# A change to a kernel

A Trainium2 kernel in raw Bass. Each change is traced through the code before it is run; then its result is given, and at the end why.

## The inputs

From the reference program:

~~~python
D_MODEL = 1024
BATCH = 1
SEQ = 512
DEPTH = 2
CHUNK = 64
CONV_W = 4
BR_W = 512
N_BRANCH = 3
DN_HEADS = 4
DN_DK = 128
DN_DV = 128
LRU_W = BR_W
LRU_BLOCKS = 8
LRU_BLK = LRU_W // LRU_BLOCKS
LRU_C = 8.0
LA_HEADS = 8
LA_HD = 64
LA_PAST = 8
LA_BAND = (LA_PAST + 1) * CHUNK
REL_CLIP = 128
MEM_LEN = 256
XA_HEADS = 4
XA_HD = D_MODEL // XA_HEADS
D_FF = 2816
ALPHA = (2 * DEPTH) ** 0.25
BETA = (8 * DEPTH) ** -0.25
LN_EPS = 1e-5
NORM_EPS = 1e-6
NEG_INF = -1e30
SPLITS = (DN_HEADS * DN_DK, DN_HEADS * DN_DK, DN_HEADS * DN_DV, DN_HEADS * DN_DV,
          DN_HEADS, DN_HEADS, LRU_W, LRU_W, LA_HEADS * LA_HD, LA_HEADS * LA_HD,
          LA_HEADS * LA_HD, N_BRANCH * D_MODEL)
N_IN = sum(SPLITS)
kernel_name = "hybrid_deltanet_rglru_chunkattn_deepnorm"
~~~

The reference program's inputs, by name, type and shape:

~~~text
x: float32 [1, 512, 1024]
mem: float32 [1, 256, 1024]
ln_g: float32 [2, 4, 1024]
ln_b: float32 [2, 4, 1024]
ffn_w12: float32 [2, 2, 1024, 5632]
ffn_w3: float32 [2, 2, 2816, 1024]
mix_w_in: float32 [2, 1024, 7688]
dn_conv_w: float32 [2, 4, 1536]
dn_a_log: float32 [2, 4]
dn_dt_bias: float32 [2, 4]
dn_norm_w: float32 [2, 128]
lru_conv_w: float32 [2, 4, 512]
lru_conv_b: float32 [2, 512]
lru_gate_w: float32 [2, 2, 8, 64, 64]
lru_gate_b: float32 [2, 2, 512]
lru_lambda: float32 [2, 512]
la_rel_bias: float32 [2, 8, 257]
w_branch: float32 [2, 3, 512, 1024]
mix_w_out: float32 [2, 1024, 1024]
xa_wq: float32 [2, 1024, 1024]
xa_wkv: float32 [2, 1024, 2048]
xa_wo: float32 [2, 1024, 1024]
~~~

## The kernel

This version passes the check below. Parts that the changes do not touch are left out, as marked.

~~~python
from contextlib import ExitStack
import numpy as np
import concourse.bass as bass
# ... lines 4 to 9 stand in the diff
P = 128
DEPTH = 2
SEQ = 512
# ... lines 13 to 19 left out
HA = 8
# ... lines 21 to 24 left out
HN = 4
CH = SEQ // P
# ... lines 27 to 34 left out
LEVELS = 7
# ... lines 36 to 44 left out
def mixer_tiles():
    tiles, unit = [], 0
    def add(kind, a, b, at=0, ends=True):
# ... lines 48 to 84 left out
FILL_LRU = 12
# ... lines 86 to 94 stand in the diff
FILL_END = PARTS_TO[INDEX["gate", 0, 1]]
def filled_before(h, step):
    at = DN_PE.index((h, step))
    return min(FILL_END, 4 * PARTS[0] + FILL_LRU + sum(parts_before(*x) for x in DN_PE[:at + 1]))
def parts_before(h, step):
    return FILL_AHEAD.get((h, step), FILL.get(step, 0) if (h, step) in CORE else 0)
# ... lines 101 to 112 left out
P_LCW = P_CW + HN * 12
P_LCB = P_LCW + KB * 4
# ... lines 115 to 124 left out
X_VALUES_OUT = 2
# ... lines 126 to 133 stand in the diff
def tokens(half):
# ... lines 135 to 159 left out
class StepSignal:
    def __init__(self, handle, steps, start=0):
        self.sem, self.steps, self.next, self.start = handle, steps, 0, start
# ... lines 163 to 168 left out
    def done(self, ins, *step):
        assert self.steps[self.next % len(self.steps)] == step, (step, self.steps[self.next % len(self.steps)])
        self.next += 1
        return ins.then_inc(self.sem, 1)
class Chain:
    def __init__(self, eng, handle):
        self.eng, self.sem, self.n = eng, handle, 0
    def link(self, ins):
        self.n += 1
        ins.then_inc(self.sem, 1)
        self.eng.wait_ge(self.sem, self.n)
def delta_steps(ahead, beside, core, tail, end):
    steps = [x for s in range(LEVELS) for x in beside(s, 0, -1)] + ahead(0)
    for h in range(HN):
        steps += core(h, lambda s: beside(s, h + 1, h - 1))
        steps += tail(h, ahead(h + 1))
    return steps + end(HN - 1)
def only(h, *steps):
    return [(h, x) for x in steps] if 0 <= h < HN else []
def pe_beside(s, n, p):
    return {1: only(n, "decay_rows"), 4: only(p, "rms_cols") + only(n, "norm_cols"), 5: only(n, "k_spread"),
            6: only(n, "q_spread")}.get(s, [])
# ... lines 191 to 203 stand in the diff
def act_tail(h, ahead):
    return only(h, "w") + only(h - 1, "y_hi") + ahead + only(h, "o", "o_sq")
# ... lines 206 to 230 stand in the diff
                  | {4 * p + 21 + n: ("g_arg", p, n) for p in range(KB) for n in range(2)}
# ... lines 232 to 237 left out
LRU_ACT += [(f"q{p}",) for p in range(KB)] + [(f"y_hi{p}",) for p in range(KB)]
# ... lines 239 to 245 stand in the diff
        def sb(name, shape, dt=F32, scope=ctx):
            return scope.enter_context(nc.sbuf_tensor(name, shape, dt))
# ... lines 248 to 250 left out
        raw = sb("raw", [P, SLOTS, UNIT])
# ... lines 252 to 257 stand in the diff
        y_sum = sb("y_sum", [P, SEQ])
# ... lines 259 to 270 left out
        with ExitStack() as mix:
# ... lines 272 to 301 left out
            with ExitStack() as dn:
                yah = sb("yah", [P, KB, SEQ], F32R, dn)
                yal = sb("yal", [P, KB, SEQ], F32R, dn)
                with ExitStack() as heads:
                    dt_ = sb("decay", [P, CH, P], F32, heads)
                    mt = sb("mt", [P, CH, P], F32, heads)
                    qk = sb("qk", [P, CH, P], F32, heads)
                    kg = sb("kg", [P, CH, P], F32, heads)
                    kd = sb("kd", [P, CH, P], F32, heads)
# ... lines 311 to 335 left out
        tt = tmp[3].rearrange("p (c m) -> p c m", c=CH)
# ... lines 337 to 345 stand in the diff
        ext_stored, bias_loaded, mem_loaded, out_stored = sem("ext_stored"), sem("bias_loaded"), sem("mem_loaded"), sem("out_stored")
# ... lines 347 to 372 left out
        turned, turned_out = Signal(sem("turned"), HA * CH), Signal(sem("turned_out"), HA * CH)
# ... lines 374 to 382 left out
        dn_pe, dn_act, dn_dve = (StepSignal(sem(n), steps) for n, steps in (("dn_pe", DN_PE), ("dn_act", DN_ACT), ("dn_dve", DN_DVE)))
# ... lines 384 to 392 left out
        aux = ctx.enter_context(nc.psum_tensor("aux", [P, 4, SEQ], F32))
        B4, B5, B6, B7 = (aux[:, n, :] for n in range(4))
# ... lines 395 to 404 left out
        def tiles(bank):
            bank = bank[:, :]
            return bank.rearrange("p (c m) -> p c m", c=CH)
# ... lines 408 to 413 left out
        def _(sp):
            x_rows = xT.rearrange("(k p) t -> p k t", p=P)
            for s in range(SLOTS):
                sp.dma_start(raw[:, s, :], stream[s]).then_inc(unit_loaded[s], 16)
                if 1 <= s < 3:
                    sp.dma_start(xf[:, :, tokens(s - 1)], x_rows[:, :, tokens(s - 1)]).then_inc(x_loaded[s - 1], 16)
            with sp.Fori(1, ROUNDS) as i:
                for s in range(SLOTS):
                    sp.wait_ge(unit_split, i * SLOTS + (s - SLOTS + 1))
                    sp.dma_start(raw[:, s, :], stream[i * SLOTS + s]).then_inc(unit_loaded[s], 16)
# ... lines 424 to 428 left out
            sp.wait_ge(out_stored, 2 * KD * 16)
# ... lines 430 to 435 stand in the diff
            pool.memset(eps_l2[:, :], 4 * NORM_EPS).then_inc(consts_set, 1)
            pool.memset(eps_0[:, :], 0.0).then_inc(consts_set, 1)
            pool.memset(rms_w[:, :], 4.0 / P).then_inc(consts_set, 1)
            def low(s):
                pool.tensor_tensor(wl[:, s, :], raw[:, s, :], wh[:, s, :].bitcast(F32), ALU.subtract).then_inc(unit_split, 1)
# ... lines 441 to 453 left out
            for l in range(DEPTH):
# ... lines 455 to 458 left out
                for odd in range(2):
                    pool.memset(aq[head_rows(1 - odd), :, odd, :], 0.0).then_inc(q_padded.sem, 1)
                    pool.wait_ge(q_padded.sem, q_padded.at(l, odd + 1))
# ... lines 462 to 467 left out
        def _(pe):
            def mm(out, w, x, start=True, stop=True):
                return pe.matmul(out, w, x, start=start, stop=stop, skip_group_check=True)
# ... lines 471 to 578 left out
            def split_tiles(l, name, norm, pieces):
                tiles_ = SPLIT[norm]
                for half in range(2):
                    steps = [(d, u, k, at, ready) for d in tiles_ for u, k, at, ready in pieces(d)]
# ... lines 583 to 640 left out
            def attention(l):
# ... lines 642 to 678 left out
                def turn(n):
# ... lines 680 to 725 left out
            def rg_lru(l):
                pe.wait_ge(lru_dve.sem, lru_dve.after(l, f"conv{KB - 1}"))
                pe.wait_ge(mix_par_loaded[0], l * 16 + 16)
                for p in range(KB):
                    if p >= 2:
                        pe.wait_ge(lru_dve.sem, lru_dve.after(l, f"xi{p - 2}"))
                    for g in range(2):
                        mm(aux[:, 2 * (p % 2) + g, :], gate_w[:, g, p, :], lc[:, p, :]).then_inc(lru_gates.sem, 1)
# ... lines 734 to 773 left out
            def delta(l):
                def dve(h, step):
                    pe.wait_ge(dn_dve.sem, dn_dve.after(l, h, step))
                def act(h, step):
                    pe.wait_ge(dn_act.sem, dn_act.after(l, h, step))
                def filled(h, step):
                    fill(l, parts_before(h, step))
# ... lines 781 to 793 left out
                def beside(s, n, p):
                    if s == 1 and n < HN:
                        if n:
                            dve(n - 1, "qk")
                        done(mm(B5, ident[0:HN, n:n + 1].broadcast_to([HN, P]), rows[0:HN, :]), n, "decay_rows")
                    if s == 4:
                        if n < HN:
                            filled(n, "norm_cols")
                            act(n, "exp_g")
                            dve(n, "decay_min")
                        else:
                            dve(n - 1, "qk")
                        if p >= 0:
                            squares_summed(p)
                        if n < HN:
                            act(n, "sq1")
                            columns(0, y_sum[:, :])
                            act(n, "sq0")
                            done(columns(1, sq_sum[:, :]), n, "norm_cols")
                    if s == 5 and n < HN:
                        dve(n - 1, "rate")
                        spread(n, 0, "k_spread")
                    if s == 6 and n < HN:
                        if p >= 0:
                            dve(p, "o_normed")
                        else:
                            dve(n, "k_normed")
                        spread(n, 1, "q_spread")
# ... lines 822 to 830 left out
                def keys_turned(n):
                    filled(n, "k_turned")
                    dve(n, "m")
# ... lines 834 to 843 stand in the diff
                    if h:
# ... lines 845 to 853 left out
                    for c in range(CH):
                        tok = slice(c * P, (c + 1) * P)
                        last = mm(tiles(B5)[:, c, :], dc[:, 1, tok], dc[:, 0, tok])
                    done(last, h, "kq")
                    filled(h, "inv0_turned")
# ... lines 859 to 866 stand in the diff
                            if h + 1 < HN:
                                dve(h + 1, "k_normed")
                            else:
# ... lines 870 to 898 stand in the diff
                    if h + 1 < HN:
                        dve(h + 1, "k_normed")
                        keys_by_keys(h + 1)
                    for c in range(CH):
# ... lines 903 to 918 left out
                        o = tiles(B5)[:, c, :]
# ... lines 920 to 929 stand in the diff
                for c in range(CH):
                    last = mm(B5[:, 2 * CH + c:2 * CH + c + 1], lr[:, HN - 1, c * P:(c + 1) * P], rms_w[:, :])
                dn_pe.done(last, HN - 1, "rms_cols")
                fill(l, parts_before(HN - 1, "o_spread"))
                pe.wait_ge(dn_dve.sem, dn_dve.after(l, HN, "rate"))
# ... lines 935 to 996 left out
            def cross_attention(l):
# ... lines 998 to 1009 left out
                def turn(n):
# ... lines 1011 to 1051 left out
                split_tiles(l, "x_out", 2, lambda d: [(UNIT0["x_out"] + d, k, k, None) for k in range(KD)])
            pe.sem_inc(att_out.sem, 1)
# ... lines 1054 to 1060 stand in the diff
                attention(l)
# ... lines 1062 to 1075 left out
        def _(act):
            chain = Chain(act, act_step)
            def fn(out, in_, func, **kw):
                return act.activation(out, in_, func, **kw)
            def tile_ready(l, name, n):
                act.wait_ge(acc_ready.sem, acc_ready.at(l, TILE0[name] + 1) + n)
            def ffn_inner(l, which):
                up = f"ffn_up{which}"
                with act.Fori(0, KF // 2) as i:
                    for m in range(2):
                        tile_ready(l, up, i * 4 + 2 * m)
                        act.wait_ge(freed_d.sem, freed_d.at(l, FREE_D[up] + 2 * m) + i * 4)
                        fn(tmp[0][:, :], acc[:, 2 * m, :], ACT.Tanh, scale=0.5).then_inc(silu_th.sem, 1)
                        act.wait_ge(freed_d.sem, freed_d.at(l, FREE_D[up] + 2 * m + 2) + i * 4)
                        fn(hh[:, i * 2 + m, :], tmp[2][:, :], ACT.Copy).then_inc(inner_hi.sem, 1)
# ... lines 1091 to 1135 left out
            def attention(l):
# ... lines 1137 to 1146 left out
                for t in range(CH):
                    tile_ready(l, "att_v", t)
                    fn(av[:, t, :], acc[:, t, :], ACT.Copy).then_inc(freed_a.sem, 1)
                act.wait_ge(lam_arg.sem, lam_arg.at(l, 1))
                fn(lam[:, 2, :], lam[:, 1, :], ACT.Exp, scale=-1.0).then_inc(lam_exp.sem, 1)
                act.wait_ge(cols_ready.sem, cols_ready.at(l, 1))
                fn(cols[:, 2, :, :], cols[:, 0, :, :], ACT.Exp).then_inc(cols_exp.sem, 1)
                for m in range(2):
                    act.wait_ge(bias_flipped.sem, bias_flipped.at(l, m + 3))
                    fn(bias[:, 2 * m + 4:2 * m + 6, :], aux[:, m + 2, :].rearrange("p (h k) -> p h k", h=2),
                       ACT.Copy).then_inc(bias_copied_late.sem, 1)
                def turned_copy(n):
                    h, i = divmod(n, CH)
                    act.wait_ge(turned.sem, turned.at(l, n + 1))
                    act.wait_ge(att_out.sem, att_out.at(l, h))
                    fn(pt[:, 0:i + 1, i * P:(i + 1) * P], tiles(aux[:, 2 + n % 2, :])[:, 0:i + 1, :],
                       ACT.Copy).then_inc(turned_out.sem, 1)
                def out_copy(h):
                    act.wait_ge(att_out.sem, att_out.at(l, h + 1))
                    r = head_rows(h)
                    fn(yc_h[r, h // 2, :], acc[r, h % 2, :], ACT.Copy).then_inc(yc_hi.sem, 1)
                for n in range(HA * CH):
# ... lines 1169 to 1171 left out
                    fn(s, s, ACT.Exp, bias=neg_max[:, n:n + 1], accum_out=row_sum[:, n:n + 1]).then_inc(exps.sem, 1)
# ... lines 1173 to 1181 left out
            def lru_beside(l, n):
                step, p = LRU_BESIDE_ACT.get(n, (None, None))
                if step == "x":
                    tile_ready(l, "lru_x", p)
                    fn(lx[:, p, :], acc[:, 2 + p % 2, :], ACT.Copy).then_inc(freed_a.sem, 1)
                elif step == "g_sq":
# ... lines 1188 to 1191 left out
                    fn(lg[:, p, :], acc[:, 2 + p % 2, :], ACT.Copy).then_inc(freed_a.sem, 1)
# ... lines 1193 to 1195 left out
            def rg_lru(l):
                def dve(step):
                    act.wait_ge(lru_dve.sem, lru_dve.after(l, step))
                def own(step):
                    act.wait_ge(lru_act.sem, lru_act.after(l, step))
# ... lines 1201 to 1226 left out
            def delta_rows(l):
                act.wait_ge(row_arg.sem, row_arg.at(l, 1))
                fn(tmp[1][0:HN, :], tmp[0][0:HN, :], ACT.Exp, scale=-1.0)
                fn(nea[0:HN, 0:1], par[0:HN, P_ALOG:P_ALOG + 1], ACT.Exp).then_inc(row_exp.sem, 1)
                fn(rows[32:32 + HN, :], B7[32:32 + HN, :], ACT.Tanh, scale=0.5).then_inc(beta_th.sem, 1)
            def mixer_tile(l, t):
                kind, a, b = MIXER[t][:3]
                tile_ready(l, "mixer", t)
                if kind == "proj":
# ... lines 1236 to 1239 left out
                    fn(dx[:, b, :] if b < 3 else dz[:, a % 2, :], acc[:, t % 4, :], ACT.Copy).then_inc(freed_a.sem, 1)
# ... lines 1241 to 1256 left out
            def delta(l):
                act.wait_ge(cols_exp.sem, cols_exp.at(l, 1))
                def dve(h, step):
                    act.wait_ge(dn_dve.sem, dn_dve.after(l, h, step))
                def pe_(h, step):
                    drain(l, filled_before(h, step))
                    act.wait_ge(dn_pe.sem, dn_pe.after(l, h, step))
# ... lines 1264 to 1272 left out
                def beside(s, n, p):
                    dc, hc = dc2[n % 2], hc2[n % 2]
                    if s == 1 and n < HN:
                        if n:
                            dve(n - 1, "q_dec")
                        pe_(n, "decay_rows")
                        done(fn(eg[:, :], B5, ACT.Exp), n, "exp_g")
# ... lines 1280 to 1290 stand in the diff
                        done(fn(sq_sum[:, :], dc[:, 0, :], ACT.Tanh, scale=0.5), n, "th0")
# ... lines 1292 to 1297 stand in the diff
                        else:
                            pe_(p, "rms_cols")
                        roots(0 if n < HN else 2, 3 if p >= 0 else 2, n - 1)
                        if n < HN:
                            dve(n, "conv2")
                            done(fn(y_sum[:, :], dc[:, 2, :], ACT.Tanh, scale=0.5), n, "th2")
                        if p >= 0:
                            z_tanh(p)
# ... lines 1306 to 1311 left out
                for s in range(LEVELS):
                    beside(s, 0, -1)
                keys_out(0)
                for h in range(HN):
# ... lines 1316 to 1325 stand in the diff
                    if h:
# ... lines 1327 to 1336 left out
            def merge(l):
                def split(d):
                    act.wait_ge(merged.sem, merged.at(l, d + 1))
                    fn(mh[:, d, :], xf[:, d, :], ACT.Copy).then_inc(merged_hi.sem, 1)
# ... lines 1341 to 1347 left out
            def memory_load(l):
                tile_ready(l, "mixer", INDEX["up", 2, KD - 1])
                act.dma_start(mraw[:, :, :], memT.rearrange("(k p) t -> p k t", p=P)).then_inc(mem_loaded, 16)
            def memory_split(l):
                act.wait_ge(mem_loaded, l * 16 + 16)
                fn(meh[:, :, :], mraw[:, :, :], ACT.Copy).then_inc(mem_hi.sem, 1)
            def cross_attention(l):
                def query_out(name, n, d, bank):
                    tile_ready(l, name, n)
                    fn(xq[:, d, :], acc[:, bank, :], ACT.Copy, scale=(DM // HX) ** -0.5).then_inc(freed_a.sem, 1)
                def high(n):
# ... lines 1359 to 1361 left out
                    fn(wh[:, n % SLOTS, :], raw[:, n % SLOTS, :], ACT.Copy).then_inc(hi_by_act, 1)
# ... lines 1363 to 1365 left out
                for n in range(KD):
# ... lines 1367 to 1369 left out
                    fn(xk[:, n, :], acc[:, n % 4, 0:MEM], ACT.Copy).then_inc(freed_a.sem, 1)
# ... lines 1371 to 1377 left out
                def out_copy(h):
                    for m in range(2):
                        act.wait_ge(x_att_out.sem, x_att_out.at(l, 2 * h + m + 1))
                        fn(oh[:, 2 * h + m, :], acc[:, 2 + m, :], ACT.Copy).then_inc(xo_hi.sem, 1)
                for n in range(HX * CH):
# ... lines 1383 to 1391 left out
                    if n == X_VALUES_OUT:
                        for t in range(4):
                            tile_ready(l, "mem_v", t)
                            fn(xv[:, t // 2, (t % 2) * SEQ:(t % 2 + 1) * SEQ], acc[:, t, :], ACT.Copy).then_inc(freed_a.sem, 1)
# ... lines 1396 to 1400 left out
            def mixer_loads(l):
                act.dma_start(gate_w[:, :, :, :], gate_w_d[l]).then_inc(mix_par_loaded[0], 16)
                act.dma_start(ba_w, ba_w_d[l]).then_inc(mix_par_loaded[1], 16)
                act.dma_start(ext[:, P - 1:3 * P - 1], table_d[l][:, 0:2 * P]).then_inc(mix_par_loaded[2], 16)
            act.sem_inc(freed_a.sem, 4)
            for half in range(2):
                act.wait_ge(x_loaded[half], 16)
                for k in range(KD):
                    fn(xh[:, k, tokens(half)], xf[:, k, tokens(half)], ACT.Copy).then_inc(x_hi.sem, 1)
            for l in range(DEPTH):
                drained[0] = KB
                act.wait_ge(x_hi.sem, x_hi.before(l))
                act.dma_start(par[:, :], par_d[l]).then_inc(par_loaded, 16)
# ... lines 1414 to 1417 left out
                act.dma_start(ext_d, ext[:, :]).then_inc(ext_stored, 16)
# ... lines 1419 to 1436 left out
        def _(dve):
            chain = Chain(dve, dve_step)
            link = chain.link
            tt_, ts_, stt_ = dve.tensor_tensor, dve.tensor_scalar, dve.scalar_tensor_tensor
# ... lines 1441 to 1444 left out
            def ffn_inner(l, which):
                up = f"ffn_up{which}"
                with dve.Fori(0, KF // 2) as i:
                    for m in range(2):
                        j = i * 2 + m
                        dve.wait_ge(silu_th.sem, silu_th.at(l, which * KF + 1) + j)
                        stt_(tmp[1][:, :], tmp[0][:, :], 1.0, acc[:, 2 * m, :], ALU.add, ALU.mult).then_inc(freed_d.sem, 1)
# ... lines 1452 to 1603 left out
            def lru_rates(l):
                lam_p = par[:, P_LAM:P_LAM + KB]
                link(ts_(lam[:, 0, :], lam_p, -1.0, None, ALU.mult))
                tt_(lam[:, 1, :], lam[:, 0, :], lam_p, ALU.max).then_inc(lam_arg.sem, 1)
# ... lines 1608 to 1613 left out
            def lru_beside(l, n):
                step, p, part = LRU_BESIDE_DVE.get(n, (None, None, None))
                if step == "conv":
                    dve.wait_ge(freed_a.sem, freed_a.at(l, FREE_A["lru_x"] + p + 1))
                    ins = conv_part(part, lc[:, p, :], lx[:, p, :], lambda tap: col(P_LCW + 4 * p + tap), col(P_LCB + p))
# ... lines 1619 to 1629 left out
            def rg_lru(l):
                def act_(step):
                    dve.wait_ge(lru_act.sem, lru_act.after(l, step))
                done = lru_dve.done
                def own(step):
                    dve.wait_ge(lru_dve.sem, lru_dve.after(l, step))
# ... lines 1636 to 1656 left out
            def delta_rows(l):
# ... lines 1658 to 1662 left out
                tt_(tmp[0][r, :], tmp[0][r, :], row_f, ALU.max).then_inc(row_arg.sem, 1)
# ... lines 1664 to 1675 left out
                dve.tensor_copy(cols[:, 0, :, :], tiles(B6)[:, :, 0:HN]).then_inc(cols_ready.sem, 1)
            drained = [KB]
            def mixer_tile(l, t):
# ... lines 1679 to 1691 left out
                tt_(xf[:, d, :], xf[:, d, :], gate, ALU.add).then_inc((partial if r else merged).sem, 1)
# ... lines 1693 to 1697 left out
            def head_conv(l, n, m):
                dve.wait_ge(freed_a.sem, freed_a.at(l, FREE_A["mixer"] + MIXER_A[INDEX["proj", n, m]]))
                dn_dve.done(conv(dc2[n % 2][:, m, :], dx[:, m, :], lambda tap: col(12 * n + P_CW + 4 * m + tap)), n, f"conv{m}")
            def delta(l):
                def act_(h, step):
                    dve.wait_ge(dn_act.sem, dn_act.after(l, h, step))
                def pe_(h, step):
                    drain(l, filled_before(h, step))
                    dve.wait_ge(dn_pe.sem, dn_pe.after(l, h, step))
                def own(h, step):
                    dve.wait_ge(dn_dve.sem, dn_dve.after(l, h, step))
# ... lines 1709 to 1714 stand in the diff
                    done(stt_(x, th[:, :], 1.0, x, ALU.add, ALU.mult), n, f"silu{m}")
# ... lines 1716 to 1728 left out
                def y_low(p):
                    act_(p, "y_hi")
                    done(low(yal[:, p, :], li[:, p, :], yah[:, p, :]), p, "y_lo")
# ... lines 1732 to 1737 stand in the diff
                            last = ts_(dt_[:, c, :], tiles(B5)[:, c, :], cols[:, 0, c, n:n + 1], 0.0, ALU.subtract, ALU.min)
                        done(last, n, "decay_min")
# ... lines 1740 to 1757 stand in the diff
                        if n < HN:
                            pe_(n, "k_spread")
                            done(tt_(dc[:, 1, :], dc[:, 1, :], B5, ALU.mult), n, "k_normed")
                            silu_of(n, 2)
                            if n == 0:
                                head_conv(l, 1, 1)
                        if p >= 0:
                            z_gated(p)
                    if s == 6:
                        if p >= 0:
                            head_out(p)
                        if n < HN:
                            pe_(n, "q_spread")
                            done(stt_(dc[:, 0, :], dc[:, 0, :], float(P) ** -0.5, B5, ALU.mult, ALU.mult), n, "q_normed")
                def keys_decayed(n):
                    own(n, "decay")
                    pe_(n, "kk")
# ... lines 1775 to 1783 stand in the diff
                        last = ts_(kd[:, c, :], tiles(B4)[:, c, :], hc2[n % 2][:, 1, c:c + 1], None, ALU.mult)
                    done(last, n, "kd")
# ... lines 1786 to 1799 stand in the diff
                    if h + 1 < HN:
                        head_conv(l, h + 1, 1 if h else 0)
# ... lines 1802 to 1817 stand in the diff
                        if c == CH - 1:
                            break
                        pe_(h, f"s{c}")
                        if c == 0:
                            done(dve.tensor_copy(state[:, :], B7[:, 0:P]), h, "s0")
                        else:
# ... lines 1824 to 1830 stand in the diff
                z_gated(HN - 1)
# ... lines 1832 to 1845 left out
            def cross_attention(l):
# ... lines 1847 to 1861 left out
                normalise(HX * CH - 1)
# ... lines 1863 to 1869 stand in the diff
                    low(xl[:, k, tokens(half)], xf[:, k, tokens(half)], xh[:, k, tokens(half)]).then_inc(x_lo.sem, 1)
# ... lines 1871 to 1890 left out
def pack(x, mem, ln_g, ln_b, ffn_w12, ffn_w3, mix_w_in, dn_conv_w, dn_a_log, dn_dt_bias, dn_norm_w, lru_conv_w,
         lru_conv_b, lru_gate_w, lru_gate_b, lru_lambda, la_rel_bias, w_branch, mix_w_out, xa_wq, xa_wkv, xa_wo):
    A = np.asarray
# ... lines 1894 to 1907 left out
    q, kk, v, z, bb, aa, lx_, lg_, aq_, ak_, av_, gl = np.split(
        np.arange(mix_w_in.shape[2]), np.cumsum([BRW] * 4 + [HN] * 2 + [BRW] * 5))
    stream, par, ba, gw = [], [], [], []
    for l in range(DEPTH):
# ... lines 1912 to 1951 left out
        for n in range(2 * KB):
            half = slice(64 * (n % 2), 64 * (n % 2) + 64)
            g[half, :, n // 2, half] = A(lru_gate_w[l])[:, n].transpose(1, 0, 2)
# ... lines 1955 to 1966 stand in the diff
    nc = bacc.Bacc("TRN2", target_bir_lowering=False, num_devices=1)
    arrays = pack(**inputs)
    ins = {n: nc.dram_tensor(n, a.shape, mybir.dt.from_np(a.dtype), kind="ExternalInput").ap() for n, a in arrays.items()}
# ... lines 1970 to 1975 stand in the diff
~~~

## The check

Each version is built for the chip and then run in the instruction-level simulator with its race detector on. The run must end, and the outputs must be finite and agree with the reference within bounds. A version can fail by a data race, a semaphore race, a deadlock, NaN or inf, wrong values, a read of memory that it has not written, or a refusal by the build. The simulator fills memory that was never written with NaN and refuses most reads of bytes that still belong to an earlier tile.

## Change 1, to the kernel above

~~~diff
--- before.py
+++ after.py
@@ -4,6 +4,8 @@
 from concourse import mybir
 F32 = mybir.dt.float32
 F32R = mybir.dt.float32r
+BF16 = mybir.dt.bfloat16
+U16 = mybir.dt.uint16
 ALU = mybir.AluOpType
 ACT = mybir.ActivationFunctionType
 AX = mybir.AxisListType
@@ -86,9 +88,9 @@
 LRU_DRAIN = {0: 20, 1: 24, 3: 28}
 FILL_AHEAD = {(0, "norm_cols"): 10, (0, "k_spread"): 4, (0, "q_spread"): 2, (0, "kk"): 2, (0, "k_turned"): 2,
               (HN - 1, "rms_cols"): 2, (HN - 1, "o_spread"): 2}
-FILL = {"v_turned": 1, "kq": 1, "inv0_turned": 1, "w": 1}
-FILL |= {f"p{s}": 2 if 1 < s < LEVELS - 1 else 1 for s in range(1, LEVELS)}
-FILL |= {f"q{s}": 1 for s in range(1, LEVELS - 1)} | {f"qt{LEVELS - 1}": 1}
+FILL = {"kq": 1, "inv0_turned": 1, "w": 1}
+FILL |= {f"{x}{s}": 1 for x in ("p", "q", "turn") for s in range(1, LEVELS)}
+FILL["turn1"] = 0
 FILL |= {f"{x}{c}": 1 for x in "vo" for c in range(CH)}
 PARTS = [(KB if k[0] == "up" else KD) // PART for k in MIXER]
 PARTS_TO = [sum(PARTS[:t + 1]) for t in range(len(MIXER))]
@@ -126,8 +128,12 @@
 X_QUERY_OUT = {4: 0, 5: 1, 7: 2, 9: 3}
 X_OUT_AHEAD = {9: [(0, 0)], 10: [(0, 1)], 11: [(1, 0)], 12: [(1, 1)], 14: [(0, 2)], 15: [(1, 2)]}
 X_AHEAD = 2
-C_ID, C_CAUSAL, C_FLIP, C_LEVEL = 0, P, 2 * P, 3 * P
-CONST = (3 + LEVELS) * P
+C_ID, C_CAUSAL, C_FLIP = 0, P, 2 * P
+CONST = 3 * P
+M_LEVEL, M_WHICH = 0, LEVELS * P
+MASKS = (2 * LEVELS - 1) * P
+ONE_BF16 = 0x3F80
+PAIRS = CH // 2
 HALF = SEQ // 2
 TILES_OF = {0: "ffn_down0", 1: "mix_out", 2: "x_out", 3: "ffn_down1"}
 SPLIT = {0: (KD - 1,), 1: (KD - 3, KD - 2, KD - 1), 2: (KD - 3, KD - 2, KD - 1), 3: (KD - 1,)}
@@ -191,13 +197,13 @@
 def pe_core(h, beside):
     steps = only(h, "v_turned", "kq", "inv0_turned")
     for s in range(1, LEVELS):
-        steps += (only(h - 1, "o_spread") if s == LEVELS - 1 else []) + only(h, f"p{s}") + beside(s) + (only(h, f"q{s}") if s < LEVELS - 1 else []) + only(h, f"qt{s}")
+        steps += (only(h - 1, "o_spread") if s == LEVELS - 1 else []) + only(h, f"p{s}") + beside(s) + only(h, f"q{s}", f"turn{s}")
     return steps
 def pe_tail(h, ahead):
     return (only(h, "w") + ahead[:1] + only(h, "v0", "o0", "s0", "v1", "o1", "s1") + ahead[1:]
             + only(h, "v2", "o2", "s2", "v3", "o3"))
 def act_beside(s, n, p):
-    return {1: only(n, "exp_g", "th1"), 2: only(n, "decay_exp", "kd_exp", "last_exp", "sq1", "th0"), 3: only(n, "sq0"),
+    return {1: only(n, "exp_g", "th1"), 2: only(n, "sq1", "th0"), 3: only(n, "sq0", "decay_exp", "kd_exp", "last_exp"),
             4: [(n - 1, "std")] + only(n, "th2") + only(p, "z_th")}.get(s, [])
 def act_core(h, beside):
     return only(h, "vk", "inv0") + [x for s in range(1, LEVELS) for x in only(h, f"p{s}") + beside(s)]
@@ -206,25 +212,24 @@
 def dve_ahead(h):
     return only(h + 1, "conv1" if h else "conv0")
 def dve_beside(s, n, p):
-    return {1: only(n, "g_last", "decay_min", "kd_arg", "silu1") + (only(n, "conv0") if n > 1 else []),
-            2: only(n, "decay", "silu0") + (only(n, "conv2") if n else []),
-            4: [(n - 1, "rate")] + (only(0, "conv2") if n == 0 else []),
+    return {1: only(n, "silu1") + (only(n, "conv0") if n > 1 else []),
+            2: only(n, "g_last", "decay_min", "kd_arg", "silu0"),
+            3: only(n, "conv2") if n else [],
+            4: [(n - 1, "rate")] + only(n, "decay") + (only(0, "conv2") if n == 0 else []),
             5: only(n, "k_normed", "silu2") + (only(1, "conv1") if n == 0 else []) + only(p, "z_gate"),
             6: only(p, "o_normed", "y") + only(n, "q_normed")}.get(s, [])
-DVE_LATE = (1, 2, 4)
 def dve_core(h, beside):
-    steps = only(h, "t0", "c1", "qk", "q_dec") + dve_ahead(h)
+    steps = only(h, "t0", "y1", "c1", "x1", "qk", "q_dec") + dve_ahead(h)
     for s in range(1, LEVELS):
-        steps += only(h, f"c{s + 1}") if s < LEVELS - 1 else []
-        steps += (beside(s) if s not in DVE_LATE else []) + (only(h, f"n{s}") if s < LEVELS - 1 else []) + only(h, f"t{s}")
-        steps += beside(s) if s in DVE_LATE else []
+        last = s == LEVELS - 1
+        steps += beside(s) + only(h, f"n{s}", "odd", "even") if last else only(h, f"c{s + 1}", f"n{s}", f"x{s + 1}", f"y{s + 1}") + beside(s)
     return steps
 def dve_tail(h, ahead):
     return (only(h, "v0", "s0") + ahead[:1] + only(h - 1, "y_lo") + only(h, "v1", "s1") + ahead[1:2] + only(h, "v2", "s2")
             + ahead[2:] + only(h, "v3"))
-DN_PE = delta_steps(lambda n: only(n, "kk", "k_turned"), pe_beside, pe_core, pe_tail, lambda p: only(p, "rms_cols", "o_spread"))
+DN_PE = delta_steps(lambda n: only(n, "kk", "k_turned", "m_turned"), pe_beside, pe_core, pe_tail, lambda p: only(p, "rms_cols", "o_spread"))
 DN_ACT = delta_steps(lambda n: only(n, "kg"), act_beside, act_core, act_tail, lambda p: [(HN, "std")] + only(p, "z_th", "y_hi"))
-DN_DVE = only(0, "conv1", "conv0") + delta_steps(lambda n: only(n, "m", "c0", "kd"), dve_beside, dve_core, dve_tail,
+DN_DVE = only(0, "conv1", "conv0") + delta_steps(lambda n: only(n, "m", "mix", "c0", "kd"), dve_beside, dve_core, dve_tail,
                      lambda p: [(HN, "rate")] + only(p, "z_gate", "o_normed", "y", "y_lo"))
 CORE = {x for h in range(HN) for x in pe_core(h, lambda s: []) + pe_tail(h, [])}
 LRU_BESIDE_DVE = ({4 * p + 5 + n: ("conv", p, n) for p in range(KB) for n in range(4)}
@@ -239,7 +244,7 @@
 LRU_DVE = [(f"conv{p}",) for p in range(KB)] + [(f"{x}{p}",) for p in range(KB) for x in ("g_arg", "g_gate")]
 LRU_DVE += [(f"{x}{p}",) for p in range(KB) for x in ("q", "xi")]
 LRU_DVE += [(x,) for p in range(KB) for x in ([f"h{p}", f"y{p}"] + ([f"y_lo{p - 1}"] if p else []))] + [(f"y_lo{KB - 1}",)]
-def trunk(nc, xT, memT, stream, par_d, ba_w_d, gate_w_d, table_d, const_d, ext_d, outT):
+def trunk(nc, xT, memT, stream, par_d, ba_w_d, gate_w_d, table_d, const_d, masks_d, ext_d, outT):
     with ExitStack() as ctx:
         def sem(name):
             return ctx.enter_context(nc.semaphore(name))
@@ -252,6 +257,8 @@
         wh = sb("wh", [P, SLOTS, UNIT], F32R)
         wl = sb("wl", [P, SLOTS, UNIT], F32R)
         const = sb("const", [P, CONST])
+        mask_bits = sb("mask_bits", [P, MASKS], U16)
+        sb("mask_fill", [P, 64])
         par = sb("par", [P, PAR])
         sb("par_fill", [P, 40])
         tmp = [sb(f"tmp{n}", [P, SEQ]) for n in range(4)]
@@ -337,9 +344,18 @@
         ident = const[:, C_ID:C_ID + P]
         flip = const[:, C_FLIP:C_FLIP + P]
         causal = const[:, C_CAUSAL:C_CAUSAL + P]
+        masks = mask_bits[:, :].bitcast(BF16)
+        def halves(t):
+            return [t[:, n * PAIRS * P:(n + 1) * PAIRS * P].rearrange("p (a m) -> p a m", a=PAIRS) for n in range(2)]
+        n_mix, x_mix = halves(tmp[0])
+        c_mix, y_mix = halves(tmp[1])
+        p_mix, t_mix = halves(tmp[2])
         def level_mask(s):
-            m = const[:, C_LEVEL + s * P:C_LEVEL + (s + 1) * P]
-            return m.rearrange("p (a b) -> p a b", a=1).broadcast_to([P, CH, P])
+            m = masks[:, M_LEVEL + s * P:M_LEVEL + (s + 1) * P]
+            return m.rearrange("p (a b) -> p a b", a=1).broadcast_to([P, PAIRS, P])
+        def which_mask(s):
+            m = masks[:, M_WHICH + (s - 1) * P:M_WHICH + s * P]
+            return m.rearrange("p (a b) -> p a b", a=1).broadcast_to([P, PAIRS, P])
         x_loaded = [sem(f"x_loaded{n}") for n in range(2)]
         const_loaded, par_loaded = sem("const_loaded"), sem("par_loaded")
         mix_par_loaded = [sem(f"mix_par_loaded{n}") for n in range(3)]
@@ -430,6 +446,7 @@
         @block.gpsimd
         def _(pool):
             pool.dma_start(const[:, :], const_d).then_inc(const_loaded, 16)
+            pool.dma_start(mask_bits[:, :], masks_d).then_inc(const_loaded, 16)
             pool.memset(ones[:, :], 1.0).then_inc(consts_set, 1)
             pool.memset(mean_w[:, :], 1.0 / DM).then_inc(consts_set, 1)
             pool.memset(eps_rms[:, :], NORM_EPS).then_inc(consts_set, 1)
@@ -834,10 +851,17 @@
                     for c in range(CH):
                         last = pe.transpose(tiles(B4)[:, c, :], dc2[n % 2][:, 1, c * P:(c + 1) * P], ident)
                     done(last, n, "k_turned")
+                def system_turned(n):
+                    if n:
+                        dve(n - 1, "s1")
+                    for a in range(PAIRS):
+                        last = pe.transpose(tiles(B7)[:, 1 + a, :], mt[:, PAIRS + a, :], ident)
+                    done(last, n, "m_turned")
                 for s in range(LEVELS):
                     beside(s, 0, -1)
                 keys_by_keys(0)
                 keys_turned(0)
+                system_turned(0)
                 for h in range(HN):
                     dc, hc = dc2[h % 2], hc2[h % 2]
                     filled(h, "v_turned")
@@ -859,8 +883,8 @@
                     dve(h, "t0")
                     act(h, "kg")
                     dve(h, "kd")
-                    for c in range(CH):
-                        last = pe.transpose(tiles(B4)[:, c, :], tt[:, c, :], ident)
+                    for a in range(PAIRS):
+                        last = pe.transpose(tiles(B4)[:, a, :], t_mix[:, a, :], ident)
                     done(last, h, "inv0_turned")
                     for s in range(1, LEVELS):
                         if s == LEVELS - 1 and h:
@@ -870,29 +894,26 @@
                                 dve(h, "rate")
                             spread(h - 1, 2, "o_spread")
                         filled(h, f"p{s}")
-                        dve(h, f"c{s}")
-                        act(h, "inv0" if s == 1 else f"p{s - 1}")
-                        if s > 1:
-                            dve(h, f"n{s - 1}")
-                        for c in range(CH):
-                            last = mm(tiles(B4)[:, c, :], tiles(tmp[1])[:, c, :], tiles(tmp[0])[:, c, :])
+                        dve(h, f"x{s}")
+                        for a in range(PAIRS):
+                            last = mm(tiles(B4)[:, a, :], c_mix[:, a, :], x_mix[:, a, :])
                         done(last, h, f"p{s}")
                         beside(s, h + 1, h - 1)
-                        filled(h, f"q{s}" if s < LEVELS - 1 else f"qt{s}")
+                        filled(h, f"q{s}")
                         act(h, f"p{s}")
+                        dve(h, f"y{s}")
+                        for a in range(PAIRS):
+                            last = mm(tiles(B7)[:, a, :], y_mix[:, a, :], p_mix[:, a, :])
+                        done(last, h, f"q{s}")
+                        filled(h, f"turn{s}")
                         if s == 1:
                             act(h, "vk")
-                        else:
-                            dve(h, f"t{s - 1}")
-                        if s < LEVELS - 1:
-                            for c in range(CH):
-                                last = mm(tiles(B7)[:, c, :], tt[:, c, :], tiles(tmp[2])[:, c, :])
-                            done(last, h, f"q{s}")
-                        for c in range(CH):
-                            last = mm(tiles(B6)[:, c, :], tiles(tmp[2])[:, c, :], tt[:, c, :])
-                        done(last, h, f"qt{s}")
+                        dve(h, f"n{s}")
+                        for a in range(PAIRS):
+                            last = pe.transpose(tiles(B6)[:, a, :], n_mix[:, a, :], ident)
+                        done(last, h, f"turn{s}")
                     filled(h, "w")
-                    dve(h, f"t{LEVELS - 1}")
+                    dve(h, "even")
                     for c in range(CH):
                         last = mm(tiles(B4)[:, c, :], kg[:, c, :], tt[:, c, :])
                     done(last, h, "w")
@@ -920,10 +941,13 @@
                         if c:
                             mm(o, state[:, :], dc[:, 0, c * P:(c + 1) * P], True, False)
                         done(mm(o, vn[:, :], qk[:, c, :], c == 0, True), h, f"o{c}")
+                        if c == 2 and h + 1 < HN:
+                            dve(h + 1, "mix")
                         if c < CH - 1:
                             done(mm(B7[:, 0:P], kd[:, c, :], vn[:, :]), h, f"s{c}")
                         if c == 1 and h + 1 < HN:
                             keys_turned(h + 1)
+                            system_turned(h + 1)
             def delta_end(l):
                 fill(l, parts_before(HN - 1, "rms_cols"))
                 pe.wait_ge(dn_act.sem, dn_act.after(l, HN - 1, "o_sq"))
@@ -1054,7 +1078,7 @@
             pe.sem_inc(x_att_out.sem, 1)
             pe.sem_inc(unit_begun, 1)
             pe.wait_ge(consts_set, 6)
-            pe.wait_ge(const_loaded, 16)
+            pe.wait_ge(const_loaded, 32)
             for l in range(DEPTH):
                 mixer_at[0] = 0
                 ffn(l, 0, 0)
@@ -1280,11 +1304,6 @@
                         dve(n, "conv1")
                         done(fn(y_sum[:, :], dc[:, 1, :], ACT.Tanh, scale=0.5), n, "th1")
                     if s == 2 and n < HN:
-                        dve(n, "decay_min")
-                        done(fn(dt_[:, :, :], dt_[:, :, :], ACT.Exp), n, "decay_exp")
-                        dve(n, "kd_arg")
-                        done(fn(hc[:, 1, :], hc[:, 1, :], ACT.Exp), n, "kd_exp")
-                        done(fn(hc[:, 0, :], hc[:, 0, :], ACT.Exp), n, "last_exp")
                         dve(n, "silu1")
                         done(fn(y_sum[:, :], dc[:, 1, :], ACT.Square), n, "sq1")
                         dve(n, "conv0")
@@ -1292,6 +1311,11 @@
                     if s == 3 and n < HN:
                         dve(n, "silu0")
                         done(fn(sq_sum[:, :], dc[:, 0, :], ACT.Square), n, "sq0")
+                        dve(n, "decay_min")
+                        done(fn(dt_[:, :, :], dt_[:, :, :], ACT.Exp), n, "decay_exp")
+                        dve(n, "kd_arg")
+                        done(fn(hc[:, 1, :], hc[:, 1, :], ACT.Exp), n, "kd_exp")
+                        done(fn(hc[:, 0, :], hc[:, 0, :], ACT.Exp), n, "last_exp")
                     if s == 4:
                         if n < HN:
                             pe_(n, "norm_cols")
@@ -1316,10 +1340,10 @@
                     pe_(h, "v_turned")
                     done(fn(vk[:, :, :], tiles(B6), ACT.Copy, scale=0.5), h, "vk")
                     pe_(h, "inv0_turned")
-                    done(fn(tmp[0][:, :], B4, ACT.Copy), h, "inv0")
+                    done(fn(n_mix, tiles(B4)[:, 0:PAIRS, :], ACT.Copy), h, "inv0")
                     for s in range(1, LEVELS):
                         pe_(h, f"p{s}")
-                        done(fn(tmp[2][:, :], B4, ACT.Copy), h, f"p{s}")
+                        done(fn(p_mix, tiles(B4)[:, 0:PAIRS, :], ACT.Copy), h, f"p{s}")
                         beside(s, h + 1, h - 1)
                     pe_(h, "w")
                     done(fn(tmp[2][:, :], B4, ACT.Copy, scale=-1.0), h, "w")
@@ -1709,6 +1733,8 @@
                 done = dn_dve.done
                 def wide(x):
                     return x.rearrange("p (a b) -> p a b", a=1).broadcast_to([P, CH, P])
+                def wide_pair(x):
+                    return x.rearrange("p (a b) -> p a b", a=1).broadcast_to([P, PAIRS, P])
                 def silu_of(n, m):
                     act_(n, f"th{m}")
                     th, x = (sq_sum, y_sum, y_sum)[m], dc2[n % 2][:, m, :]
@@ -1732,6 +1758,10 @@
                 def beside(s, n, p):
                     dc, hc = dc2[n % 2], hc2[n % 2]
                     if s == 1 and n < HN:
+                        silu_of(n, 1)
+                        if n > 1:
+                            head_conv(l, n, 0)
+                    if s == 2 and n < HN:
                         act_(n, "exp_g")
                         done(dve.tensor_copy(hc[:, 0, :].rearrange("p (c a) -> p c a", a=1), tiles(B5)[:, :, P - 1:P]), n, "g_last")
                         for c in range(CH):
@@ -1740,18 +1770,15 @@
                         own(n, "g_last")
                         done(tt_(hc[:, 1, :].rearrange("p (c a) -> p c a", a=1), hc[:, 0, :].rearrange("p (c a) -> p c a", a=1),
                                  cols[:, 0, :, n:n + 1], ALU.subtract), n, "kd_arg")
-                        silu_of(n, 1)
-                        if n > 1:
-                            head_conv(l, n, 0)
-                    if s == 2 and n < HN:
-                        act_(n, "decay_exp")
-                        done(tt_(dt_[:, :, :], dt_[:, :, :], wide(causal), ALU.mult), n, "decay")
                         silu_of(n, 0)
-                        if n:
-                            head_conv(l, n, 2)
+                    if s == 3 and 0 < n < HN:
+                        head_conv(l, n, 2)
                     if s == 4:
                         drain(l, filled_before(n, "norm_cols") if n < HN else filled_before(p, "rms_cols"))
                         inverse_roots(0 if n < HN else 2, 3 if p >= 0 else 2, n - 1)
+                        if n < HN:
+                            act_(n, "decay_exp")
+                            done(tt_(dt_[:, :, :], dt_[:, :, :], wide(causal), ALU.mult), n, "decay")
                         if n == 0:
                             head_conv(l, 0, 2)
                     if s == 5:
@@ -1775,9 +1802,12 @@
                     for c in range(CH):
                         last = stt_(mt[:, c, :], tiles(B4)[:, c, :], cols[:, 1, c, n:n + 1], dt_[:, c, :], ALU.mult, ALU.mult)
                     done(last, n, "m")
+                def systems_mixed(n):
+                    pe_(n, "m_turned")
+                    done(tt_(mt[:, 0:PAIRS, :], mt[:, 0:PAIRS, :], tiles(B7)[:, 1:1 + PAIRS, :], ALU.add), n, "mix")
                 def level_0(n):
-                    own(n, "m")
-                    done(tt_(tiles(tmp[1]), mt[:, :, :], level_mask(0), ALU.mult), n, "c0")
+                    own(n, "mix")
+                    done(tt_(c_mix, mt[:, 0:PAIRS, :], level_mask(0), ALU.mult), n, "c0")
                 def keys_last(n):
                     act_(n, "kg")
                     for c in range(CH):
@@ -1786,14 +1816,18 @@
                 for s in range(LEVELS):
                     beside(s, 0, -1)
                 keys_decayed(0)
+                systems_mixed(0)
                 level_0(0)
                 keys_last(0)
                 for h in range(HN):
                     dc, hc = dc2[h % 2], hc2[h % 2]
                     own(h, "c0")
-                    done(tt_(tt[:, :, :], wide(ident), tiles(tmp[1]), ALU.subtract), h, "t0")
+                    done(tt_(t_mix, wide_pair(ident), c_mix, ALU.subtract), h, "t0")
                     own(h, "t0")
-                    done(tt_(tiles(tmp[1]), mt[:, :, :], level_mask(1), ALU.mult), h, "c1")
+                    done(tt_(y_mix, t_mix, which_mask(1), ALU.mult), h, "y1")
+                    done(tt_(c_mix, mt[:, 0:PAIRS, :], level_mask(1), ALU.mult), h, "c1")
+                    act_(h, "inv0")
+                    done(tt_(x_mix, n_mix, which_mask(1), ALU.mult), h, "x1")
                     pe_(h, "kq")
                     done(tt_(qk[:, :, :], tiles(B5), dt_[:, :, :], ALU.mult), h, "qk")
                     done(tt_(dc[:, 0, :], dc[:, 0, :], eg[:, :], ALU.mult), h, "q_dec")
@@ -1802,16 +1836,22 @@
                     for s in range(1, LEVELS):
                         if s < LEVELS - 1:
                             pe_(h, f"p{s}")
-                            done(tt_(tiles(tmp[1]), mt[:, :, :], level_mask(s + 1), ALU.mult), h, f"c{s + 1}")
-                        if s not in DVE_LATE:
+                            done(tt_(c_mix, mt[:, 0:PAIRS, :], level_mask(s + 1), ALU.mult), h, f"c{s + 1}")
+                        else:
                             beside(s, h + 1, h - 1)
+                        pe_(h, f"q{s}")
+                        done(tt_(n_mix, n_mix, tiles(B7)[:, 0:PAIRS, :], ALU.subtract), h, f"n{s}")
+                        own(h, f"n{s}")
+                        turned = tiles(B6)[:, 0:PAIRS, :]
                         if s < LEVELS - 1:
-                            pe_(h, f"q{s}")
-                            done(tt_(tmp[0][:, :], tmp[0][:, :], B7, ALU.subtract), h, f"n{s}")
-                        pe_(h, f"qt{s}")
-                        done(tt_(tt[:, :, :], tt[:, :, :], tiles(B6), ALU.subtract), h, f"t{s}")
-                        if s in DVE_LATE:
+                            done(tt_(x_mix, n_mix, which_mask(s + 1), ALU.mult), h, f"x{s + 1}")
+                            pe_(h, f"turn{s}")
+                            done(tt_(y_mix, turned, which_mask(s + 1), ALU.mult), h, f"y{s + 1}")
                             beside(s, h + 1, h - 1)
+                        else:
+                            done(tt_(tt[:, PAIRS:CH, :], n_mix, wide_pair(causal), ALU.mult), h, "odd")
+                            pe_(h, f"turn{s}")
+                            done(tt_(tt[:, 0:PAIRS, :], turned, wide_pair(causal), ALU.mult), h, "even")
                     for c in range(CH):
                         pe_(h, f"v{c}")
                         done(ts_(vn[:, :], B6[:, 0:P], cols[:, 1, c, h:h + 1], None, ALU.mult), h, f"v{c}")
@@ -1824,7 +1864,9 @@
                             act_(h, "last_exp")
                             done(stt_(state[:, :], state[:, :], hc[:, 0, c:c + 1], B7[:, 0:P], ALU.mult, ALU.add), h, f"s{c}")
                         if h + 1 < HN:
-                            (keys_decayed, level_0, keys_last)[c](h + 1)
+                            (keys_decayed, systems_mixed, level_0)[c](h + 1)
+                            if c == 2:
+                                keys_last(h + 1)
                         if c == 0 and h:
                             y_low(h - 1)
                 inverse_roots(2, 3, HN)
@@ -1863,7 +1905,7 @@
                 out_low(HX - 1)
             dve.sem_inc(freed_d.sem, 4)
             dve.wait_ge(consts_set, 6)
-            dve.wait_ge(const_loaded, 16)
+            dve.wait_ge(const_loaded, 32)
             for half in range(2):
                 for k in range(KD):
                     dve.wait_ge(x_hi.sem, half * KD + k + 1)
@@ -1955,12 +1997,12 @@
         gw.append(g)
     i = np.arange(P)
     const = [np.eye(P), i[:, None] <= i[None, :], np.eye(P)[::-1]]
-    for s in range(LEVELS):
-        b = 1 << s
-        const.append((i[:, None] // b % 2 == 0) & (i[None, :] // b == i[:, None] // b + 1))
+    masks = [i[None, :] >> s == (i[:, None] >> s) ^ 1 for s in range(LEVELS)]
+    masks += [np.where((i >> s)[:, None] % 2, i[:, None] <= i[None, :], i[:, None] >= i[None, :]) for s in range(1, LEVELS)]
     return {"in_xT": np.ascontiguousarray(A(x)[0].T), "in_memT": np.ascontiguousarray(A(mem)[0].T),
             "in_stream": np.concatenate(stream, 0), "in_par": np.stack(par), "in_ba_w": np.stack(ba),
-            "in_gate_w": np.stack(gw), "in_table": A(la_rel_bias), "in_const": np.concatenate(const, 1).astype(np.float32)}
+            "in_gate_w": np.stack(gw), "in_table": A(la_rel_bias), "in_const": np.concatenate(const, 1).astype(np.float32),
+            "in_masks": (np.concatenate(masks, 1) * ONE_BF16).astype(np.uint16)}
 def kernel(**inputs):
     import concourse.bacc as bacc
     from concourse.bass_utils import run_bass_kernel_spmd
@@ -1970,6 +2012,6 @@
     ext_d = nc.dram_tensor("rel_scratch", (HA, 3 * P - 1), F32).ap()
     out = nc.dram_tensor("out_xT", (DM, SEQ), F32, kind="ExternalOutput").ap()
     trunk(nc, ins["in_xT"], ins["in_memT"], ins["in_stream"], ins["in_par"], ins["in_ba_w"], ins["in_gate_w"],
-          ins["in_table"], ins["in_const"], ext_d, out)
+          ins["in_table"], ins["in_const"], ins["in_masks"], ext_d, out)
     got = run_bass_kernel_spmd(nc, [arrays], core_ids=[0]).results[0]["out_xT"]
     return np.ascontiguousarray(got.T)[None]
~~~

### Trace

1. Hunks in order.
- Dtypes BF16 and U16 are added.
- `FILL` is re-spread over `p/q/turn`.
- `const` shrinks to 3P. `mask_bits` [P, 13·128] u16 and `mask_fill` are added.
- The step lists gain `m_turned`, `turn`, `mix`, `x`, `y`, `odd` and `even`; decay and silu steps move.
- `tmp[0..2]` are split into halves n/x, c/y and p/t.
- Pool issues a second DMA on `const_loaded`; the PE and DVE waits become 32.
- PE uses half-width products in B4, B7 and B6, and `system_turned` writes B7 columns 128..383.
- ACT copies halves and moves decay_exp, kd_exp and last_exp to level 3.
- DVE gets the new level loop.
- The host builds `in_masks`.

2. Space. `const` loses 7·128·4 = 3584 bytes per partition. `mask_bits` adds 13·128·2 = 3328 and `mask_fill` 64·4 = 256, in all 3584. The net growth is zero.

3. Mask indices. `level_mask(s)` covers s·128 for s 0..6. `which_mask(s)` starts at 896 + (s-1)·128; for s = 6 it ends at 1664 = `MASKS`. The host concatenates 7 + 6 matrices. In `i[None, :] >> s == (i[:, None] >> s) ^ 1` the xor binds before the comparison, so this is the sibling mask. True times 0x3F80 is bf16 1.0. The u16 to bf16 bitcast keeps the element size.

4. Does the mixed algorithm give the right inverse? mt[c] is upper including the diagonal, because `causal` is i<=j. `mix` adds the transpose of chunk a+2, so X has U_a above and U_{a+2}^T below; sibling masks skip the diagonal. `t0` = I − C0 is right for 2x2 blocks in both triangles. With n = T^T: p = C^T(n∘w) and q = (t∘w)^T p, so T_new = T − (n∘w)^T C (t∘w).
For s = 1, block (even, odd): w is lower on even rows, so (n∘w)^T is upper T_ee; w is upper on odd rows, so t∘w is upper T_oo. That is T_ee U T_oo. Block (odd, even) gives lower T_oo L T_ee. Both are correct, and the same holds up to s = 6.
At the end the upper part of n is T_{a+2}, and `odd` puts n∘causal in `tt[:, PAIRS:CH, :]`. The turned copy's upper part is T_a, put by `even` in chunks 0..1. The values agree.

5. Do the issued steps match the lists, given the assert in `done`? DVE head start: t0, y1, c1, x1, qk, q_dec, conv; the list is the same. s = 1..5: c, n, x, y, beside in both. s = 6: beside, n6, odd, even in both. The DVE tail is v0 s0 m y_lo v1 s1 mix v2 s2 c0 kd v3, which `(keys_decayed, systems_mixed, level_0)[c]` plus `keys_last` at c = 2 produces. PE: p, beside, q, turn; the tail gives k_turned, m_turned after s1. ACT level 3: sq0, decay_exp, kd_exp, last_exp in both.

6. Fill totals. Before: four single steps, p = 1+2·4+1 = 10, q = 5, qt6 = 1, so 20. After: three single steps, p = 6, q = 6, turn = 5, so 20. `m_turned` has no fill. PE calls `filled` for p, q and turn, so the counts used by `filled_before` are really issued.

7. B7 as shared bank. `system_turned(n)` waits `dve(n - 1, "s1")`, so DVE has read B7[:, 0:P] before PE writes columns 128..383. DVE `mix` waits `pe_(n, "m_turned")`. The next PE write, s2, stands behind `dve(h + 1, "mix")`. For n = 0 there is no wait in that function; the earlier uses of B7 by ACT and DVE (in `delta_rows` and `rg_lru`) come before exp_g in ACT's queue and before decay_min in DVE's, and PE waits `act(n, "exp_g")` and `dve(n, "decay_min")` in beside 4. The Trainium skill states ACT is strict FIFO. q1 follows x1, so it follows mix. q{s} waits y{s}, after n{s-1} read B7.

8. B4. p1 lost its wait for `inv0`; it now waits x1, and x1 follows `act_(h, "inv0")` on DVE. That covers ACT's read of B4 too. p{s} for s>1: PE waited `act(h, f"p{s-1}")` before q{s-1}. `w` follows that wait for s = 6.

9. B6. turn1 waits `act(h, "vk")`. turn{s} comes after q{s}, which waited y{s}, DVE's last read of turn{s-1}. v0 comes after w, which waits `even`.

10. SBUF halves. c{s+1} overwrites c_mix after `pe_(h, p{s})`. x{s+1} overwrites x_mix after q{s}, hence after p{s}. y{s+1} waits turn{s}, after q{s} has read y. n{s} overwrites n_mix after q{s}, which PE issues after turn{s-1}; the skill says matmuls complete in program order.
t0 of head h+1 writes the tmp[2] half that held `w`. DVE waited `pe_(h, "v3")`, so PE has read w. ACT writes all of tmp[2] after pe w, which follows `even`. Same-engine reads have `own(n{s})`, `own("t0")`, `own("mix")`. x1 reads ACT's n_mix after its wait.

11. Moved decay work. `decay_min` at DVE level 2 waits exp_g (ACT level 1) and reads B5; PE next writes B5 in beside 4 behind `dve(n, "decay_min")`. ACT level 3 waits decay_min; `decay` at DVE level 4 waits decay_exp; m has `own(n, "decay")`. qk of head h read dt_ earlier on DVE, and the next `decay_min` is ordered behind it by a chain: PE waits `dve(n - 1, "qk")` before decay_rows, ACT's exp_g waits decay_rows, and DVE waits exp_g. th1/silu1/sq1 alternate on y_sum, th0/silu0/sq0 on sq_sum, each with a wait.

12. Can the moves close a cycle? Level 2: PE p2 needs x2, then q2 needs ACT p2, n2 needs q2, turn2 needs n2, y3 needs turn2, then DVE beside 2. PE beside 4 comes after p4, needing x4 from DVE level 3, past decay_min. ACT beside 4 waits norm_cols, which needs sq0 from ACT level 3. DVE level 4 `rate` waits std only after y5. At s = 6 DVE runs beside first, while PE runs its beside before q6. No cycle. In the tail, PE m_turned needs m and s1, both ahead of mix on DVE.
conv2 moves from level 2 to 3. The guard on dx's reuse is in left-out ACT lines, so a cycle there cannot be excluded from print.

13. Operand rules. `mix`, `n`, `y` and `even` each take at most one PSUM input; all start at partition 0. bf16 masks beside fp32 data are converted on read, since the engine computes in fp32. Matmul inputs stay fp32 and each output lies within one bank.

14. `const_loaded`. Both DMAs add 16, and 32 is reached only when both have fully landed, which is the full-count rule the Trainium skill gives. The two waits shown are raised to 32; any other waiter would lie in left-out lines.

15. Weighing. No fault is found. The riskiest new access is PE's transpose into B7 between s1 and s2, closed by `dve(n - 1, "s1")` before and `dve(h + 1, "mix")` after. The residual risk is the fill schedule against the later conv2. The forecast is a pass.

Verdict before the run: it passes the check (chance of passing: 83 in 100).

### Result

The version passed the check. It also gave the right result on a Trainium2 chip.

## Why change 1 passed

A near version deadlocked:

~~~text
DeadlockException: Deadlock detected!
simulate(): machine quiescent with 41 timeline(s) still parked — deadlock:
  core 0 I-14165: parked on SemWait { wait: SyncWait { sync_type: semaphore, id: 121, ant_name: Some("acc_ready"), wait_mode: sem_ge_imm, wait_value: Some(100), wait_reg: None }, receive_overhead_ns: 4 }
  core 0 I-17278: parked on SemWait { wait: SyncWait { sync_type: semaphore, id: 173, ant_name: Some("dn_pe"), wait_mode: sem_ge_imm, wait_value: Some(73), wait_reg: None }, receive_overhead_ns: 7 }
[cut]
~~~

From that version to this one:

~~~diff
--- before.py
+++ after.py
@@ -223,6 +223,5 @@
     for s in range(1, LEVELS):
         last = s == LEVELS - 1
-        steps += only(h, f"n{s}", "odd", "even") if last else only(h, f"c{s + 1}", f"n{s}", f"x{s + 1}", f"y{s + 1}")
-        steps += beside(s)
+        steps += beside(s) + only(h, f"n{s}", "odd", "even") if last else only(h, f"c{s + 1}", f"n{s}", f"x{s + 1}", f"y{s + 1}") + beside(s)
     return steps
 def dve_tail(h, ahead):
@@ -1839,4 +1838,6 @@
                             pe_(h, f"p{s}")
                             done(tt_(c_mix, mt[:, 0:PAIRS, :], level_mask(s + 1), ALU.mult), h, f"c{s + 1}")
+                        else:
+                            beside(s, h + 1, h - 1)
                         pe_(h, f"q{s}")
                         done(tt_(n_mix, n_mix, tiles(B7)[:, 0:PAIRS, :], ALU.subtract), h, f"n{s}")
@@ -1847,9 +1848,9 @@
                             pe_(h, f"turn{s}")
                             done(tt_(y_mix, turned, which_mask(s + 1), ALU.mult), h, f"y{s + 1}")
+                            beside(s, h + 1, h - 1)
                         else:
                             done(tt_(tt[:, PAIRS:CH, :], n_mix, wide_pair(causal), ALU.mult), h, "odd")
                             pe_(h, f"turn{s}")
                             done(tt_(tt[:, 0:PAIRS, :], turned, wide_pair(causal), ALU.mult), h, "even")
-                        beside(s, h + 1, h - 1)
                     for c in range(CH):
                         pe_(h, f"v{c}")
~~~

It holds because on the last level DVE runs its side work before it waits for PE's `q6`. At s = 6, PE issues `p6`, then `beside(s, h + 1, h - 1)`, whose `dve(p, "o_normed")` stands ahead of `q6`. DVE makes `o_normed` in `head_out(p)`, inside its own level-6 `beside`. The passing code therefore has `else: beside(s, h + 1, h - 1)` ahead of `pe_(h, f"q{s}")`.

The near version called `beside` after `n6`, `odd` and `even`. DVE then waited for `q6` before it could make `o_normed`, while PE waited for `o_normed` before it could issue `q6`. For h = 0, PE waits for `k_normed` instead, made at level 5, so the cycle first closes at h = 1.

The message agrees. In `DN_PE`, 7 steps precede head 0, its core adds 25 and its tail 15, giving 47. In head 1, `o_spread` is 70, `p6` 71, `q_spread` 72 and `q6` 73. The parked `dn_pe` wait is for 73. The part of the message shown does not print the waiting engine or PE's own wait; the `o_normed` side is read from the code. The `acc_ready` wait for 100 is likely a consequence.

The rule comes from the code: each engine meets its waits in program order.

The trace in hindsight. Step 12 decided it: "At s = 6 DVE runs beside first, while PE runs its beside before q6" is exactly the order that the near version broke, though the step did not name `o_normed`. The mask extents, the 20 fill parts and the zero net space growth all recount. Two doubts rested on left-out lines: the reuse of `dx` behind the later `conv2` in step 12, and other waiters on `const_loaded` in step 14. The simulator pass shows that neither fails the check; the chip result, given separately, was right.

To carry over. When a change reorders side work around a wait in paired engine loops, check for each level that no engine waits, ahead of the awaited step, for a product that the other engine makes only after that step, and try the first head that has both neighbours.
